# A change to a kernel

A Trainium2 kernel in Tile. Each change is traced through the code before it is run; then its result is given, and at the end why.

## The inputs

From the reference program:

~~~python
D_MODEL = 1024
BATCH = 1
SEQ = 1024
DEPTH = 1
CTX_LEN = 256
GRID_W = 64
GLA_HEADS = 4
GLA_DK = 128
GLA_DV = 256
GLA_KW = GLA_HEADS * GLA_DK
GLA_VW = GLA_HEADS * GLA_DV
GATE_RANK = 16
GATE_NORM = 16.0
CHUNK = 64
ROPE_BASE = 10000.0
POOL_WINDOWS = (2, 4, 8, 16)
POOL_GROUPS = 4
POOL_W = D_MODEL
POOL_GW = POOL_W // POOL_GROUPS
EPS = 1e-6
IN_SPLITS = (GLA_KW, GLA_KW, GLA_VW, GLA_VW, GATE_RANK, GATE_RANK, POOL_W, POOL_W, D_MODEL, D_MODEL)
D_IN = 2 * GLA_KW + 2 * GLA_VW + 2 * GATE_RANK + 2 * POOL_W + 2 * D_MODEL
kernel_name = "hybrid_gla_pool_prefix_dit"
_drawn_inputs = setup_inputs
def setup_inputs(seed: int = 0) -> dict:
    key = jax.random.key(seed)
    ks = jax.random.split(key, 24)
    f32 = jnp.float32
    nrm = lambda k, s, sc: jax.random.normal(k, s, f32) * sc
    return {
        "x": nrm(ks[0], (BATCH, SEQ, D_MODEL), 1.0),
        "c": nrm(ks[1], (BATCH, D_MODEL), 1.0),
        "ctx": nrm(ks[2], (BATCH, CTX_LEN, D_MODEL), 1.0),
        "c_ctx": nrm(ks[3], (D_MODEL,), 1.0),
        "w_mod": nrm(ks[4], (DEPTH, D_MODEL, 3 * D_MODEL), D_MODEL ** -0.5),
        "b_mod": nrm(ks[5], (DEPTH, 3 * D_MODEL), 0.01),
        "norm_g": 1.0 + nrm(ks[6], (DEPTH, D_MODEL), 0.1),
        "w_in": nrm(ks[7], (DEPTH, D_MODEL, D_IN), D_MODEL ** -0.5),
        "w_gate_up_f": nrm(ks[8], (DEPTH, GATE_RANK, GLA_KW), GATE_RANK ** -0.5),
        "b_gate_f": jax.random.uniform(ks[9], (DEPTH, GLA_KW), f32, 1.0, 5.0),
        "w_gate_up_b": nrm(ks[10], (DEPTH, GATE_RANK, GLA_KW), GATE_RANK ** -0.5),
        "b_gate_b": jax.random.uniform(ks[11], (DEPTH, GLA_KW), f32, 1.0, 5.0),
        "gla_norm_g": 1.0 + nrm(ks[12], (DEPTH, GLA_DV), 0.1),
        "w_pool": nrm(ks[13], (DEPTH, POOL_GROUPS, POOL_GW, POOL_GW), POOL_GW ** -0.5),
        "pool_scale": 1.0 + nrm(ks[14], (DEPTH, POOL_W), 0.1),
        "w_branch_a": nrm(ks[15], (DEPTH, GLA_VW, D_MODEL), GLA_VW ** -0.5),
        "w_branch_b": nrm(ks[16], (DEPTH, POOL_W, D_MODEL), POOL_W ** -0.5),
        "w_out": nrm(ks[17], (DEPTH, D_MODEL, D_MODEL), D_MODEL ** -0.5),
        "final_norm_g": 1.0 + nrm(ks[18], (D_MODEL,), 0.1),
    }
def setup_inputs(seed=0):
    import zlib
    import numpy as np
    out = dict(_drawn_inputs(seed))
    spreads = {}
    factors = {'b_mod': 4.914}
    for name, (base, spread) in spreads.items():
        noise = np.random.default_rng([zlib.crc32(name.encode()), seed]).standard_normal(out[name].shape)
        drawn = base * np.exp(spread * noise) if base else spread * noise
        out[name] = __import__('jax').numpy.asarray(drawn.astype(out[name].dtype))
    for name, factor in factors.items():
        out[name] = (out[name] * factor).astype(out[name].dtype)
    return out
~~~

## The kernel

This version passes the check below.

~~~python
from contextlib import ExitStack, nullcontext
import numpy as np
import concourse.bass as bass
import concourse.tile as tile
from concourse import mybir
from concourse._compat import with_exitstack
F32 = mybir.dt.float32
F32R = mybir.dt.float32r
U8 = mybir.dt.uint8
AF = mybir.ActivationFunctionType
ALU = mybir.AluOpType
P = 128
D = 1024
KT = D // P
L = 1024
LC = 256
NH = 4
HALF = 512
CPH = HALF // P
INV_NORM = 1.0 / 16.0
EPS = 1e-6
LEVELS = (64, 32, 16, 8, 4, 2, 1)
WINDOWS = (2, 4, 8, 16)
PAD = 8
O_Q, O_K, O_V, O_ZA, O_LR, O_UB, O_ZB, O_GA, O_GB = 0, 512, 1024, 2048, 3072, 3104, 4128, 5152, 6176
R_C, R_CC, R_BSH, R_BSC, R_NG, R_PS, R_BF, R_BB, R_GG, N_ROWS = 0, 8, 16, 24, 32, 40, 48, 52, 56, 58
C_ID, C_ONE, C_M, C_CNT, N_CONST = 0, 128, 256, 258, 284
BUFS = dict(h=32, wr=2, wh=4, wl=4, z=2, t8=1, lr=5, s2=8, sw=2, v=8, qk=8, bx=1, A=2, kt=2, S=6, S0=4, on=1,
            dec=4, r2=4)
BANKS = dict(pj=3, sc=2, o=1, st=1, tr=1)
@with_exitstack
def hybrid_kernel(ctx: ExitStack, tc: tile.TileContext, x, ctx_in, rows, w_mod, b_gate_row,
                  w_in, w_up_f, w_up_b, w_pool, w_a, w_b, w_out, fin_g, consts, masks, rope, out):
    nc = tc.nc
    sb = ctx.enter_context(tc.tile_pool(name="sb", bufs=1))
    ps = ctx.enter_context(tc.tile_pool(name="ps", bufs=1, space=bass.MemoryType.PSUM))
    dr = ctx.enter_context(tc.tile_pool(name="dr", bufs=1, space=bass.MemoryType.DRAM))
    n_tiles = [0]
    def T(tag, shape, dt=F32):
        n_tiles[0] += 1
        return sb.tile(shape, dt, name=f"{tag}_{n_tiles[0]}", tag=tag, bufs=BUFS[tag])
    def PT(tag):
        n_tiles[0] += 1
        return ps.tile([P, HALF], F32, name=f"p{tag}_{n_tiles[0]}", tag=tag, bufs=BANKS[tag])
    def const(name, shape, dt=F32):
        return sb.tile(shape, dt, name=name)
    def act(out, in_, func=AF.Copy, **kw):
        return nc.scalar.activation(out, in_, func, **kw)
    def tt(out, a, b, op):
        return nc.vector.tensor_tensor(out=out, in0=a, in1=b, op=op)
    def ts(out, a, s1, op0, s2=None, op1=None):
        if op1 is None:
            return nc.vector.tensor_scalar(out=out, in0=a, scalar1=s1, scalar2=None, op0=op0)
        return nc.vector.tensor_scalar(out=out, in0=a, scalar1=s1, scalar2=s2, op0=op0, op1=op1)
    def stt(out, a, s, b, op0, op1):
        return nc.vector.scalar_tensor_tensor(out=out, in0=a, scalar=s, in1=b, op0=op0, op1=op1)
    def mm(out, lhsT, rhs, start, stop):
        return nc.tensor.matmul(out, lhsT=lhsT, rhs=rhs, start=start, stop=stop)
    def load(out, in_):
        return nc.sync.dma_start(out=out, in_=in_)
    def split(hi, lo, src):
        act(hi, src)
        tt(lo, src, hi.bitcast(F32), ALU.subtract)
    def chunks(ap, n=P):
        return ap.rearrange("p (c n) -> p c n", n=n)
    cst = const("cst", [P, N_CONST])
    load(cst, consts)
    ident = cst[:, C_ID:C_ID + P]
    ones = cst[:, C_ONE:C_ONE + P]
    m_lo = cst[:, C_M:C_M + 1]
    m_sgn = cst[:, C_M + 1:C_M + 2]
    rows_sb = T("on", [N_ROWS, P])
    load(rows_sb, rows)
    cols = const("cols", [P, N_ROWS])
    pcol = PT("tr")
    nc.tensor.transpose(pcol[:, :N_ROWS], rows_sb, ident[:N_ROWS, :N_ROWS])
    silc = const("silc", [P, KT, 2])
    act(silc.rearrange("p k s -> p s k"), chunks(pcol[:, R_C:R_C + 16], KT), AF.Silu)
    act(cols, pcol[:, :N_ROWS])
    b1 = const("b1", [P, KT])
    ts(b1, cols[:, R_BSC:R_BSC + KT], 1.0, ALU.add)
    mhalf = const("mhalf", [P, 1])
    nc.vector.memset(mhalf, -0.5)
    msk = const("msk", [P, len(LEVELS), P], U8)
    pow_in = const("pow_in", [P, 10])
    rstd0 = const("rstd0", [P, 10])
    ssq = const("ssq", [P, 10, 2])
    junk = T("A", [P, HALF])
    xs = [None] * 10
    def load_x(t):
        tag = "S0" if t < 2 else "v" if t < 6 else "qk"
        loaded.append(t)
        src = ctx_in[t * P:(t + 1) * P] if t < 2 else x[(t - 2) * P:(t - 1) * P]
        xs[t] = [T(tag, [P, HALF]) for dh in range(2)]
        for dh in range(2):
            load(xs[t][dh], src[:, dh * HALF:(dh + 1) * HALF])
    def normalise(t):
        for dh in range(2):
            act(junk, xs[t][dh], AF.Square, accum_out=ssq[:, t, dh:dh + 1])
        tt(pow_in[:, t:t + 1], ssq[:, t, 0:1], ssq[:, t, 1:2], ALU.add)
        ts(pow_in[:, t:t + 1], pow_in[:, t:t + 1], 1.0 / D, ALU.mult, EPS, ALU.add)
        nc.gpsimd.tensor_tensor(out=rstd0[:, t:t + 1], in0=pow_in[:, t:t + 1], in1=mhalf, op=ALU.pow)
        for dh in range(2):
            ts(xs[t][dh], xs[t][dh], rstd0[:, t:t + 1], ALU.mult)
    def low_rank_weights():
        wraw = T("wr", [P, KT, 32])
        load(wraw, w_in[:, O_LR:O_LR + 32].rearrange("(k p) n -> p k n", p=P))
        wlh, wll = T("wh", [P, KT, 32], F32R), T("wl", [P, KT, 32], F32R)
        split(wlh, wll, wraw)
        wlr = T("z", [P, KT, 2, 2, 2, 16], F32R)
        for d in range(2):
            for part, srcw in enumerate((wlh, wll)):
                for rep in range(2):
                    act(wlr[:, :, d, part, rep, :], srcw[:, :, d * 16:(d + 1) * 16].bitcast(F32))
        wup = T("wr", [P, HALF])
        for rep in range(4):
            load(wup[rep * 16:(rep + 1) * 16], w_up_f)
            load(wup[64 + rep * 16:64 + (rep + 1) * 16], w_up_b)
        wup_hi, wup_lo = T("lr", [P, HALF], F32R), T("lr", [P, HALF], F32R)
        split(wup_hi, wup_lo, wup)
        return wlr, wup_hi, wup_lo
    sA = const("sA", [P, KT, 2])
    shA = const("shA", [P, KT, 2])
    pmt = PT("o")
    sil4 = const("sil4", [P, KT, 4])
    nc.gpsimd.memset(sil4, 0.0)
    act(sil4[:, :, 0:2], silc)
    cs4 = const("cs4", [P, KT, 4], F32R)
    split(cs4[:, :, 0:2], cs4[:, :, 2:4], silc)
    def modulate(kt, t0, n, c, ptag):
        pt = PT(ptag)
        for i in range(n // P):
            nc.tensor.transpose(pt[:, i * P:(i + 1) * P],
                                xs[t0 + i][kt // 4][:, (kt % 4) * P:(kt % 4 + 1) * P], ident)
        return pt[:, :n], sA[:, kt, c:c + 1], shA[:, kt, c:c + 1]
    hH = [[None] * KT for _ in range(2)]
    hL = [[None] * KT for _ in range(2)]
    def split_rows(kt, t0, n, c, hi, lo):
        pt, sc_c, sh_c = modulate(kt, t0, n, c, ("sc", "pj")[kt % 2])
        hf = T("s2", [P, n])
        if kt % 2:
            act(hf, pt, AF.Identity, scale=sc_c, bias=sh_c)
            act(hi, hf)
        else:
            act(hi, pt, AF.Identity, scale=sc_c, bias=sh_c)
            ts(hf, pt, sc_c, ALU.mult, sh_c, ALU.add)
        tt(lo, hf, hi.bitcast(F32), ALU.subtract)
    def latent_rows(g, kts):
        for kt in kts:
            hH[g][kt], hL[g][kt] = T("h", [P, HALF], F32R), T("h", [P, HALF], F32R)
            split_rows(kt, 2 + g * 4, HALF, 0, hH[g][kt], hL[g][kt])
    hcH, hcL = [None] * KT, [None] * KT
    def context_rows():
        for kt in range(KT):
            if kt % 2 == 0:
                hc2, lc2 = T("S", [P, 2, LC], F32R), T("v", [P, 2, LC], F32R)
            hcH[kt], hcL[kt] = hc2[:, kt % 2, :], lc2[:, kt % 2, :]
            split_rows(kt, 0, LC, 1, hcH[kt], hcL[kt])
    token_tiles = [2, 3, 4, 5, 0, 1, 6, 7, 8, 9]
    loaded = []
    for b in range(4):
        s_, half_ = b % 2, b // 2
        c0 = s_ * D + half_ * HALF
        pm = PT("st" if b % 2 else "tr")
        if b == 2:
            wlr, wup_hi, wup_lo = low_rank_weights()
        for kt in range(KT):
            w = T("h", [P, HALF])
            load(w, w_mod[kt * P:(kt + 1) * P, c0:c0 + HALF])
            if kt % 2 == 1 and token_tiles and b * KT + kt in (1, 3, 5, 7, 17, 19, 21, 23, 25, 27):
                load_x(token_tiles.pop(0))
                normalise(loaded[-1])
            if kt % 2 == 0:
                mm(pm[:4], sil4[:, kt, :], w, kt == 0, kt == KT - 1)
                continue
            hi, lo = T("wh", [P, HALF], F32R), T("wl", [P, HALF], F32R)
            split(hi, lo, w)
            mm(pm[:4], cs4[:, kt, :], hi, kt == 0, False)
            mm(pm[:4], cs4[:, kt, :], lo, False, kt == KT - 1)
        mrow = T("on", [4, HALF])
        act(mrow, pm[:4])
        for i in range(4):
            nc.tensor.transpose(pmt[:, b * 16 + i * 4:b * 16 + i * 4 + 4], mrow[:, i * P:(i + 1) * P], ident[:4, :4])
        mv = chunks(pmt[:, b * 16:b * 16 + 16], 4)
        ks = slice(half_ * 4, half_ * 4 + 4)
        col4 = lambda ap: chunks(ap, 1).to_broadcast([P, 4, 2])
        if s_ == 0:
            tt(shA[:, ks, :], mv[:, :, 2:4], col4(cols[:, R_BSH + half_ * 4:R_BSH + half_ * 4 + 4]), ALU.add)
            tt(shA[:, ks, :], shA[:, ks, :], mv[:, :, 0:2], ALU.add)
        else:
            tt(sA[:, ks, :], mv[:, :, 2:4], col4(b1[:, ks]), ALU.add)
            tt(sA[:, ks, :], sA[:, ks, :], mv[:, :, 0:2], ALU.add)
            tt(sA[:, ks, :], sA[:, ks, :], col4(cols[:, R_NG + half_ * 4:R_NG + half_ * 4 + 4]), ALU.mult)
        if b == 1:
            latent_rows(0, range(4))
    for t in token_tiles:
        load_x(t)
    for t in token_tiles:
        normalise(t)
    ahead = [False]
    def wslot(src, shape, col_scale=None):
        _, nk, n = shape
        per = HALF // n
        parts = []
        with tc.high_priority() if ahead[0] else nullcontext():
            raw = T("wr", shape)
            load(raw, src)
            if col_scale is not None:
                tt(raw, raw, col_scale.rearrange("p (k n) -> p k n", k=1).to_broadcast(shape), ALU.mult)
            for k0 in range(0, nk, per):
                kn = min(per, nk - k0)
                hi, lo = T("wh", [P, kn, n], F32R), T("wl", [P, kn, n], F32R)
                split(hi, lo, raw[:, k0:k0 + kn, :])
                parts += [(hi[:, i, :], lo[:, i, :]) for i in range(kn)]
        return parts
    def wcols(w, c0, n=P):
        return w[:, c0:c0 + n].rearrange("(k p) n -> p k n", p=P)
    def wquad(w, c0, col_scale=None):
        parts = []
        for kh in range(2):
            src = w[kh * HALF:(kh + 1) * HALF, c0:c0 + 256]
            parts += wslot(src.rearrange("(k p) n -> p k n", p=P), [P, 4, 256], col_scale)
        return parts
    def proj_t(w, rhs_hi, rhs_lo, n):
        pt = PT("pj")
        nk = len(w)
        for k in range(nk):
            whi, wlo = w[k]
            mm(pt[:, :n], whi, rhs_hi[k], k == 0, False)
            mm(pt[:, :n], whi, rhs_lo[k], False, False)
            mm(pt[:, :n], wlo, rhs_hi[k], False, k == nk - 1)
        return pt
    def proj_n(w, lhs_hi, lhs_lo, tok):
        pt = PT("pj")
        for k in range(KT):
            whi, wlo = w[k]
            mm(pt[:, :256], lhs_hi[k][:, tok], whi, k == 0, False)
            mm(pt[:, :256], lhs_hi[k][:, tok], wlo, False, False)
            mm(pt[:, :256], lhs_lo[k][:, tok], whi, False, k == KT - 1)
        return pt
    R = [None] * 3
    def low_rank(seg, rh, rl):
        n = LC if seg == 0 else HALF
        pt = PT("pj")
        for k in range(KT):
            wl_k = wlr[:, k].rearrange("p d a r n -> p (d a r n)")
            mm(pt[:, :n], wl_k, rh[k], k == 0, False)
            mm(pt[:, :n], wl_k, rl[k], False, k == KT - 1)
        hi_t, t_t = T("sw", [P, HALF], F32R), T("sw", [P, HALF])
        act(hi_t[:, :n], pt[:, :n])
        act(t_t[:, :n], pt[:, :n], scale=m_lo)
        R[seg] = T("lr", [P, HALF], F32R)
        stt(R[seg][:, :n], hi_t[:, :n].bitcast(F32), m_sgn, t_t[:, :n], ALU.mult, ALU.add)
    def gate_in(pt, h, d, seg, n):
        rr = R[seg][64 * d:64 * d + 64, :n]
        for i, w in enumerate((wup_hi, wup_lo)):
            mm(pt, w[64 * d:64 * d + 64, h * P:(h + 1) * P], rr, i == 0, i == 1)
        return cols[:, R_BF + 4 * d + h:R_BF + 4 * d + h + 1]
    def scan(out, src, init):
        nc.vector.tensor_tensor_scan(out=out, data0=ones[:, :out.shape[-1]], data1=src, initial=init,
                                     op0=ALU.mult, op1=ALU.add)
    S0 = [None] * NH
    def ctx_gates():
        e = [T("z", [P, 2, 2, LC]) for _ in range(2)]
        xm = T("bx", [P, 2, 2, 2, LC])
        xm = [xm[:, i] for i in range(2)]
        for h in range(NH):
            pt = PT("o")
            for d in range(2):
                pd = pt[:, d * LC:(d + 1) * LC]
                bcol = gate_in(pd, h, d, 0, LC)
                act(e[h // 2][:, h % 2, d, :], pd, AF.Abs, bias=bcol)
                ts(xm[h // 2][:, h % 2, d, :], pd, bcol, ALU.add, 0.0, ALU.min)
        for t in e:
            act(t, t, AF.Exp, scale=-1.0)
        for t in e:
            act(t, t, AF.Ln, bias=1.0)
        for h in range(NH):
            ls, eh = xm[h // 2][:, h % 2], e[h // 2][:, h % 2]
            tt(ls, ls, eh, ALU.subtract)
            for c in range(2):
                c0, c1 = c * P, (c + 1) * P
                scan(eh[:, 0, c0:c1], ls[:, 0, c0:c1], eh[:, 0, c0 - 1:c0] if c else 0.0)
            scan(eh[:, 1, 1:P], ls[:, 1, 0:P - 1], 0.0)
            scan(eh[:, 1, P:LC], ls[:, 1, P - 1:LC - 1], eh[:, 1, P - 1:P])
        for t in e:
            nc.gpsimd.memset(t[:, :, 1, 0:1], 0.0)
        return [e[h // 2][:, h % 2] for h in range(NH)]
    def transpose_k(src, tag):
        pt = PT("tr")
        for i in range(CPH):
            nc.tensor.transpose(pt[:, i * P:(i + 1) * P], src[i], ident)
        kT = T(tag, [P, CPH, P])
        act(kT, chunks(pt))
        return kT
    def ctx_k(wk):
        kc = T("s2", [P, LC])
        act(kc, proj_t(wk, hcH, hcL, LC)[:, :LC])
        return kc
    def ctx_v(wv):
        vc = T("S", [P, 2, 256])
        for t in range(2):
            act(vc[:, t, :], proj_n(wv, hcH, hcL, slice(t * P, (t + 1) * P))[:, :256])
        return vc
    def weights_k(h):
        return wslot(wcols(w_in, O_K + h * P), [P, KT, P])
    def weights_v(h):
        return wquad(w_in, O_V + h * 256)
    def ctx_state(h, kc, vc):
        bc, xc = e_ctx[h][:, 0, :], e_ctx[h][:, 1, :]
        kk = T("kt", [P, 2, LC])
        tt(kk[:, 0, :], bc[:, LC - 1:LC].to_broadcast([P, LC]), bc, ALU.subtract)
        act(kk[:, 0, :], kk[:, 0, :], AF.Exp, scale=INV_NORM)
        act(kk[:, 1, :], xc, AF.Exp, scale=INV_NORM)
        tt(kk, kk, kc.rearrange("p (d n) -> p d n", d=1).to_broadcast([P, 2, LC]), ALU.mult)
        kT = transpose_k([kk[:, d, t * P:(t + 1) * P] for d in range(2) for t in range(2)], "on")
        pt = PT("st")
        for d in range(2):
            for c in range(2):
                mm(pt[:, d * 256:(d + 1) * 256], kT[:, d * 2 + c, :], vc[:, c, :], c == 0, c == 1)
        S0[h] = T("S0", [P, 2, 256])
        act(S0[h], chunks(pt, 256))
    def rope_apply(pt, hf, scale):
        q = T("qk", [P, HALF])
        act(q, pt, scale=scale)
        sw = T("sw", [P, HALF])
        for a in range(2):
            for b in range(2):
                o = a * 64 + b * 32
                i = a * 64 + (1 - b) * 32
                load(sw[o:o + 32], q[i:i + 32])
        sl = slice(hf * HALF, (hf + 1) * HALF)
        tt(q, q, cosT[:, sl], ALU.mult)
        tt(sw, sw, sinT[:, sl], ALU.mult)
        tt(q, q, sw, ALU.add)
        return q
    def head_v(h, st):
        wv = weights_v(h)
        for t in range(8):
            if t % 2 == 0:
                vt = T("v", [P, 2, 256])
            pt = proj_n(wv, hH[t // CPH], hL[t // CPH], slice((t % CPH) * P, (t % CPH + 1) * P))
            act(vt[:, t % 2, :], pt[:, :256])
            st["v"].append(vt[:, t % 2, :])
        return wv
    def head_k(h, st):
        wk = weights_k(h)
        for hf in range(2):
            st["k"][hf] = rope_apply(proj_t(wk, hH[hf], hL[hf], HALF), hf, 1.0)
        return wk
    def head_q(h, st):
        wq = wslot(wcols(w_in, O_Q + h * P), [P, KT, P])
        for hf in range(2):
            st["q"][hf] = rope_apply(proj_t(wq, hH[hf], hL[hf], HALF), hf, float(P) ** -0.5)
    def new_head():
        return {"q": [None, None], "k": [None, None], "v": []}
    DEC_OFF = {2: 0, 4: 256, 8: 384, 16: 448, 32: 480, 64: 496, 128: 504}
    N_DEC = 508
    def outer(t, n):
        return t.rearrange("p (g f n) -> p g f n", f=4, n=n)[:, :, 0:4:3, :]
    def inner(t, n):
        return t.rearrange("p (g f n) -> p g f n", f=4, n=n)[:, :, 1:3, :]
    def level(t, hl):
        t = t.rearrange("p n d -> p (n d)").rearrange("p (g x) -> p g x", x=4 * hl)[:, :, 1:4 * hl - 1]
        return t.rearrange("p g (s r) -> p g s r", s=2)[:, :, :, 0:2 * hl - 1:2]
    def gates(h):
        both = T("bx", [P, 2, 2, HALF])
        e, one = [both[:, hf] for hf in range(2)], [None, None]
        for hf in (1, 0):
            one[hf] = [T("s2", [P, HALF]) for _ in range(2)]
            for d in range(2):
                pt = PT(('o', 'tr', 'sc', 'sc')[2 * hf + d])
                bcol = gate_in(pt, h, d, hf + 1, HALF)
                for t in range(2):
                    a = 0 if d != t else 1
                    src = chunks(pt, 2)[:, :, t:t + 1]
                    act(chunks(e[hf][:, a, :], 2)[:, :, t:t + 1], src, AF.Abs, bias=bcol)
                    ts(chunks(one[hf][a], 2)[:, :, t:t + 1], src, bcol, ALU.add, 0.0, ALU.min)
        act(both, both, AF.Exp, scale=-1.0)
        act(both, both, AF.Ln, bias=1.0)
        for hf in (1, 0):
            for a in range(2):
                tt(one[hf][a], one[hf][a], e[hf][:, a, :], ALU.subtract)
            src = one[hf]
            for hl in (2, 4, 8, 16, 32, 64, 128):
                n = HALF // hl
                dst = [e[hf][:, a, DEC_OFF[hl]:DEC_OFF[hl] + n] for a in range(2)]
                for a in range(2):
                    tt(dst[a].rearrange("p (g f n) -> p g f n", f=2, n=1), outer(src[a], 1), inner(src[1 - a], 1),
                       ALU.add)
                src = dst
        for hf in (1, 0):
            for a in range(2):
                act(one[hf][a], one[hf][a], AF.Exp, scale=INV_NORM)
        act(both[:, :, :, :N_DEC], both[:, :, :, :N_DEC], AF.Exp, scale=INV_NORM)
        return one, e
    def level_scores(hl, A, q, k):
        pl = PT("sc")
        n = P // (2 * hl)
        for c in range(CPH):
            mm(pl[:, c * P:(c + 1) * P], k[:, c * P:(c + 1) * P], level(q, hl)[:, c * n:(c + 1) * n], True, True)
        li = LEVELS.index(hl)
        nc.vector.copy_predicated(A, msk[:, li:li + 1, :].to_broadcast([P, CPH, P]), chunks(pl))
    def double_q(hl, t, dec):
        t = level(t, hl)
        dec = dec.rearrange("p (g s n) -> p g s n", s=2, n=1)[:, :, ::-1, :]
        tt(t, t, dec.to_broadcast([P, HALF // (2 * hl), 2, hl]), ALU.mult)
    def double_k(hl, cur, rest, dec):
        shape = [P, HALF // (4 * hl), 2, hl]
        new = T("s2", [P, HALF])
        (nc.vector.tensor_copy if hl < 1 else act)(inner(new, hl), inner(rest, hl))
        tt(outer(new, hl), outer(cur, hl), inner(dec, 1).to_broadcast(shape), ALU.mult)
        tt(inner(rest, hl), inner(cur, hl), outer(dec, 1).to_broadcast(shape), ALU.mult)
        return new
    def head_scores(h, st, decays):
        one, e = decays
        res = [None, None]
        for hf in (1, 0):
            q, k = st["q"][hf], st["k"][hf]
            A = T("A", [P, CPH, P])
            pd = PT("sc")
            for c in range(CPH):
                cs = slice(c * P, (c + 1) * P)
                mm(pd[:, cs], k[:, cs], q[:, cs], True, True)
            stt(A, chunks(pd), 2.0, ident.rearrange("p (c n) -> p c n", c=1).to_broadcast([P, CPH, P]),
                ALU.mult, ALU.mult)
            qd = T("z", [P, L + 2 * PAD])[:, :L].rearrange("p (n d) -> p n d", d=2)
            q2 = q.rearrange("p (g s n) -> p g s n", s=2, n=1)
            tt(level(qd, 1), q2, one[hf][0].rearrange("p (g s n) -> p g s n", s=2, n=1), ALU.mult)
            tt(qd.rearrange("p (g s) d -> p g (s d)", s=2)[:, :, 0:4:3], chunks(q, 2), chunks(one[hf][1], 2), ALU.mult)
            ck = k
            dec = one[hf]
            for hl in LEVELS[::-1]:
                level_scores(hl, A, qd, ck)
                ck = double_k(hl, ck, k, dec[0])
                double_q(hl, qd, dec[1])
                dec = [e[hf][:, a, DEC_OFF[2 * hl]:DEC_OFF[2 * hl] + HALF // (2 * hl)] for a in range(2)]
            dc = T("dec", [P, 2, CPH])
            act(dc, e[hf][:, :, DEC_OFF[P]:N_DEC])
            by_chunk = []
            for c in range(CPH):
                cs, o = slice(c * P, (c + 1) * P), c % 2
                by_chunk.append((qd[:, cs, 0], qd[:, cs, 1], (ck, k)[o][:, cs], (k, ck)[o][:, cs],
                                 dc[:, 1 - o, c:c + 1], dc[:, o, c:c + 1]))
            res[hf] = A, list(zip(*by_chunk))
        return res
    def gla(h, st, decays):
        v = st["v"]
        ST = [T("S", [P, 2, 256]) for _ in range(6)]
        slots = [t[:, i, :] for t in ST for i in range(2)]
        Sb = slots[:7] + [S0[h][:, 1, :]]
        Sf = [S0[h][:, 0, :]] + slots[7:11] + slots[:3]
        scores = head_scores(h, st, decays)
        for hf in (1, 0):
            _, (_, _, _, kb, _, db) = scores[hf]
            kT = transpose_k(kb, "kt")
            for c in range(CPH - 1, -1, -1):
                ch = hf * CPH + c
                if ch == 0:
                    continue
                if c % 2 == 1:
                    pt = chunks(PT("st"), 256)
                mm(pt[:, c % 2, :], kT[:, c, :], v[ch], True, True)
                stt(Sb[ch - 1], Sb[ch], db[c], pt[:, c % 2, :], ALU.mult, ALU.add)
        for hf in range(2):
            A, (qf, qb, kf, _, df, _) = scores[hf]
            kT = transpose_k(kf, "kt")
            for c in range(CPH):
                ch = hf * CPH + c
                if ch == 7:
                    continue
                if c % 2 == 0:
                    pt = chunks(PT("st"), 256)
                mm(pt[:, c % 2, :], kT[:, c, :], v[ch], True, True)
                stt(Sf[ch + 1], Sf[ch], df[c], pt[:, c % 2, :], ALU.mult, ALU.add)
            for cp in range(2):
                po = chunks(PT(('o', 'sc', 'tr', 'o')[2 * hf + cp]), 256)
                on = T(('sw', 'sw', 'A', 'on')[2 * hf + cp], [P, 2, 256])
                r2 = T("r2", [P, 3, 2])
                for j in range(2):
                    c = cp * 2 + j
                    ch = hf * CPH + c
                    mm(po[:, j, :], A[:, c, :], v[ch], True, False)
                    mm(po[:, j, :], qf[c], Sf[ch], False, False)
                    mm(po[:, j, :], qb[c], Sb[ch], False, True)
                    act(on[:, j, :], po[:, j, :], AF.Square, accum_out=r2[:, 0, j:j + 1])
                ts(r2[:, 1, :], r2[:, 0, :], 1.0 / 256, ALU.mult, EPS, ALU.add)
                nc.gpsimd.tensor_tensor(out=r2[:, 2, :], in0=r2[:, 1, :], in1=mhalf.to_broadcast([P, 2]), op=ALU.pow)
                for j in range(2):
                    act(on[:, j, :], po[:, j, :], scale=r2[:, 2, j:j + 1])
                c0 = hf * CPH + cp * 2
                load(o_dram[h][c0:c0 + 2].rearrange("c p n -> p c n"), on)
    msk_f = T("bx", [P, len(LEVELS), P])
    load(msk_f, masks)
    nc.vector.tensor_copy(msk, msk_f)
    rope_t = T("t8", [P, 2, L])
    load(rope_t, rope)
    cosT, sinT = rope_t[:, 0, :], rope_t[:, 1, :]
    latent_rows(0, range(4, KT))
    low_rank(1, hH[0], hL[0])
    context_rows()
    low_rank(0, hcH, hcL)
    latent_rows(1, range(0, KT))
    low_rank(2, hH[1], hL[1])
    e_ctx = ctx_gates()
    st = new_head()
    wk = head_k(0, st)
    kc = ctx_k(wk)
    head_q(0, st)
    decays = gates(0)
    wv = head_v(0, st)
    ctx_state(0, kc, ctx_v(wv))
    ahead[0] = True
    for h in range(1, NH):
        ctx_state(h, ctx_k(weights_k(h)), ctx_v(weights_v(h)))
    o_dram = [dr.tile([KT, P, 256], F32, name=f"o{h}") for h in range(NH)]
    ga_dram = [dr.tile([P, L], F32, name=f"ga{i}") for i in range(2 * NH)]
    for h in range(NH):
        gla(h, st, decays)
        if h + 1 < NH:
            st = new_head()
            decays = gates(h + 1)
            head_k(h + 1, st)
            head_q(h + 1, st)
            head_v(h + 1, st)
    def pool_gate(g):
        zb = [[None, None], [None, None]]
        for m in range(2):
            wz = wslot(wcols(w_in, O_ZB + g * 256 + m * P), [P, KT, P])
            for hf in range(2):
                zb[m][hf] = T("qk", [P, HALF])
                act(zb[m][hf], proj_t(wz, hH[hf], hL[hf], HALF), AF.Silu)
        return zb
    OPS = ("R11", "T2", "T3", "T1", "R21", "T4", "R22")
    gb_dram = [{n: dr.tile([P, HALF], F32, name=f"gb{g}_{n}") for n in OPS} for g in range(4)]
    cnt0 = [C_CNT + sum(WINDOWS[:g]) - g for g in range(4)]
    def pool_pad():
        u = T("t8", [P, 2, L + 2 * PAD])
        nc.gpsimd.memset(u[:, :, :PAD], 0.0)
        nc.gpsimd.memset(u[:, :, PAD + L:], 0.0)
        return u
    def pool_u(g):
        u = pool_pad()
        for m in range(2):
            wu = wslot(wcols(w_in, O_UB + g * 256 + m * P), [P, KT, P])
            for hf in range(2):
                act(u[:, m, PAD + hf * HALF:PAD + (hf + 1) * HALF], proj_t(wu, hH[hf], hL[hf], HALF))
        return u
    def pool_diff(g, u):
        w = WINDOWS[g]
        half = w // 2
        s = [T("z", [P, L + 2 * PAD]) for _ in range(2)]
        a, b = 1, PAD + L + 7
        tt(s[0][:, a:b], u[:, a - 1:b - 1], u[:, a:b], ALU.add)
        cur, step = 0, 1
        while step * 2 < w:
            a, b = a + step, b - step
            tt(s[1 - cur][:, a:b], s[cur][:, a - step:b - step], s[cur][:, a + step:b + step], ALU.add)
            cur, step = 1 - cur, step * 2
        sv = s[cur][:, PAD:PAD + L]
        for c0, n, t0 in ((cnt0[g], half, 0), (cnt0[g] + half, half - 1, L - half + 1)):
            if n:
                tt(sv[:, t0:t0 + n], sv[:, t0:t0 + n], cst[:, c0:c0 + n], ALU.mult)
        stt(sv, sv, 1.0 / w, u[:, PAD:PAD + L], ALU.mult, ALU.subtract)
        res = []
        for hf in range(2):
            res.append((T("s2", [P, HALF], F32R), T("s2", [P, HALF], F32R)))
            split(*res[hf], sv[:, hf * HALF:(hf + 1) * HALF])
        return res
    def block_values(g, r11, r12, r22, r21):
        dst = gb_dram[g]
        load(dst["R11"], r11)
        load(dst["R22"], r22)
        load(dst["R21"], r21)
        tt(r11, r12, r11, ALU.subtract)
        load(dst["T1"], r11)
        tt(r12, r22, r12, ALU.subtract)
        load(dst["T3"], r12)
        tt(r22, r22, r11, ALU.subtract)
        load(dst["T2"], r22)
        tt(r21, r21, r22, ALU.subtract)
        load(dst["T4"], r21)
    def pool_mix(g, d, zb):
        wp = wslot(w_pool[g].rearrange("(k p) n -> p k n", p=P), [P, 2, 256])
        for m in range(2):
            kt = 2 * g + m
            wpm = [tuple(t[:, m * P:(m + 1) * P] for t in pair) for pair in wp]
            for hf in range(2):
                pt = proj_t(wpm, [d[i][hf][0] for i in range(2)], [d[i][hf][1] for i in range(2)], HALF)
                z_ = zb[m][hf]
                stt(z_, pt, cols[:, R_PS + kt:R_PS + kt + 1], z_, ALU.mult, ALU.mult)
        block_values(g, zb[0][0], zb[0][1], zb[1][1], zb[1][0])
    half_tile = {}
    def slot2(tag, dt=F32R):
        if tag in ("t8", "bx"):
            if (tag, dt) in half_tile:
                row = half_tile.pop((tag, dt))[:, 1, :]
            else:
                half_tile[tag, dt] = T(tag, [P, 2, L + (2 * PAD if tag == "t8" else 0)], dt)
                row = half_tile[tag, dt][:, 0, :]
            return row[:, :HALF], row[:, HALF:L]
        if tag == "z":
            big = T("z", [P, L + 2 * PAD], dt)
            return big[:, :HALF], big[:, HALF:L]
        return T(tag, [P, HALF], dt), T(tag, [P, HALF], dt)
    def half(ap, hf):
        return ap[:, hf * HALF:(hf + 1) * HALF]
    def f(t):
        return t.bitcast(F32)
    def block_operands(o, val):
        def put(n, v):
            if n not in o:
                o[n] = slot2(tags[n])
                split(*o[n], v)
        r11, r12, r22, r21, tags = val
        put("R11", r11)
        tt(r11, r12, r11, ALU.subtract)
        tt(r12, r22, r12, ALU.subtract)
        put("R22", r22)
        tt(r22, r22, r11, ALU.subtract)
        put("R21", r21)
        tt(r21, r21, r22, ALU.subtract)
        for n, v in (("T2", r22), ("T3", r12), ("T1", r11), ("T4", r21)):
            put(n, v)
        return o
    def operands_h(g, tags, temps):
        k0, k1 = 2 * g, 2 * g + 1
        o = {"R11": (hH[0][k0], hL[0][k0]), "R21": (hH[0][k1], hL[0][k1]), "R22": (hH[1][k1], hL[1][k1])}
        val = [T(t, [P, HALF]) for t in temps]
        for v, (hf, kt) in zip(val, ((0, k0), (1, k0), (1, k1), (0, k1))):
            tt(v, f(hH[hf][kt]), f(hL[hf][kt]), ALU.add)
        return block_operands(o, val + [tags])
    def operands_dram(src, tags):
        o = {}
        for n in OPS:
            raw = T("qk", [P, HALF])
            load(raw, src[n])
            o[n] = slot2(tags[n])
            split(*o[n], raw)
        return o
    n_pieces = [0]
    piece_tag = ["h"]
    def block_weights(w, c0):
        raw = [T("wr", [P, 4, 256]) for _ in range(2)]
        for j in range(2):
            load(raw[j], w[:, c0:c0 + 256].rearrange("(g j p) n -> j p g n", j=2, p=P)[j])
        (l11, l21), (l12, l22) = [(r[:, :, :P], r[:, :, P:]) for r in raw]
        def piece():
            n_pieces[0] += 1
            th, tl = (("wh", "wl"), ("wh", "wl"), (piece_tag[0],) * 2)[n_pieces[0] % 3]
            return T(th, [P, 4, P], F32R), T(tl, [P, 4, P], F32R)
        res = {}
        def put(n, v):
            res[n] = piece()
            split(*res[n], v)
        put("L11", l11)
        s1 = T("on", [P, 4, P])
        tt(s1, l21, l22, ALU.add)
        tt(l21, l11, l21, ALU.subtract)
        tt(l11, s1, l11, ALU.subtract)
        put("S2", l11)
        put("S3", l21)
        put("S1", s1)
        put("L12", l12)
        tt(l12, l12, l11, ALU.subtract)
        put("L22", l22)
        put("S4", l12)
        return res
    PRODUCTS = (("L11", "R11"), ("S2", "T2"), ("S3", "T3"), ("S1", "T1"), ("L12", "R21"), ("L22", "T4"), ("S4", "R22"))
    BANK_CYCLE = ("pj", "sc", "pj", "sc", "pj")
    n_banks = [0]
    def block_product(w, c0, ops, outs, post, by_rows=False, pre=None):
        with tc.high_priority():
            wt = block_weights(w, c0)
        if pre:
            pre()
        (o11, o12), (o21, o22) = outs
        def part(pt, i, g):
            (a_hi, a_lo), (x_hi, x_lo) = wt[PRODUCTS[i][0]], ops[g][PRODUCTS[i][1]]
            mm(pt, a_hi[:, g, :], x_hi, g == 0, False)
            mm(pt, a_hi[:, g, :], x_lo, False, False)
            mm(pt, a_lo[:, g, :], x_hi, False, g == 3)
        def take(pt, i):
            if i == 0:
                act(o11, pt)
            elif i == 1:
                tt(o12, o11, pt, ALU.add)
            elif i == 2:
                tt(o21, o12, pt, ALU.add)
            elif i == 3:
                tt(o22, o21, pt, ALU.add)
                tt(o12, o12, pt, ALU.add)
                post(1, 1)
            elif i == 4:
                tt(o11, o11, pt, ALU.add)
                post(0, 0)
            elif i == 5:
                tt(o21, o21, pt, ALU.add)
                post(1, 0)
            else:
                tt(o12, o12, pt, ALU.add)
                post(0, 1)
        if by_rows:
            banks = [PT(t) for t in ("pj", "pj", "pj", "sc", "sc", "o", "st")]
            for g in range(4):
                for i in range(7):
                    part(banks[i], i, g)
            for i in range(7):
                take(banks[i], i)
            return
        for i in range(7):
            n_banks[0] += 1
            pt = PT(BANK_CYCLE[n_banks[0] % 5])
            for g in range(4):
                part(pt, i, g)
            take(pt, i)
    h_tags = {"T2": ["v"] * 4, "T3": ["lr", "lr", "S0", "S0"], "T1": ["S", "S", "S", "A"], "T4": ["bx", "bx", "kt", "sw"]}
    h_ops = []
    order = (1,0,2,3)
    def pool_gate_blocks(g, by_rows=False):
        outs = [[T("qk", [P, HALF]) for _ in range(2)] for _ in range(2)]
        block_product(w_in, O_ZB + g * 256, h_ops, outs,
                      lambda m, hf: act(outs[m][hf], outs[m][hf], AF.Silu), by_rows)
        return outs
    def pool_u_blocks(g, by_rows=False):
        u = pool_pad()
        outs = [[u[:, m, PAD + hf * HALF:PAD + (hf + 1) * HALF] for hf in range(2)] for m in range(2)]
        block_product(w_in, O_UB + g * 256, h_ops, outs, lambda m, hf: None, by_rows)
        return u
    def add_h_ops():
        k = len(h_ops)
        h_ops.append(operands_h(k, {n: t[k] for n, t in h_tags.items()},
                                ("A", "A", "sw", "sw") if k < 3 else ("wh", "wh", "wl", "wl")))
    def out_tiles(tag="s2"):
        return [[T(tag, [P, HALF]) for _ in range(2)] for _ in range(2)]
    sg_dram = [[dr.tile([P, L], F32, name=f"sg{i}_{m}") for m in range(KT)] for i in range(2)]
    def gate_pair(i, mp, tag="s2"):
        outs = out_tiles(tag)
        def post(m, hf):
            act(outs[m][hf], outs[m][hf], AF.Sigmoid)
            load(half(sg_dram[i][2 * mp + m], hf), outs[m][hf])
        block_product(w_in, (O_GB, O_GA)[i] + mp * 256, h_ops, outs, post)
    zb, d, u, h = {}, {}, {}, range(4)
    u[0] = pool_u(order[0])
    zb[0] = pool_gate(order[0])
    d[0] = [pool_diff(order[0], u[0][:, m, :]) for m in range(2)]
    u[1] = pool_u(order[1])
    for _ in range(4):
        add_h_ops()
    pool_mix(order[0], d[0], zb[0])
    d[1] = [pool_diff(order[1], u[1][:, m, :]) for m in range(2)]
    u[2] = pool_u_blocks(order[2])
    zb[1] = pool_gate_blocks(order[1])
    pool_mix(order[1], d[1], zb[1])
    zb[2] = pool_gate_blocks(order[2])
    d[2] = [pool_diff(order[2], u[2][:, m, :]) for m in range(2)]
    pool_mix(order[2], d[2], zb[2])
    u[3] = pool_u_blocks(order[3])
    zb[3] = pool_gate_blocks(order[3])
    d[3] = [pool_diff(order[3], u[3][:, m, :]) for m in range(2)]
    gate_pair(0, 0, "h")
    pool_mix(order[3], d[3], zb[3])
    piece_tag[0] = "qk"
    def release_order(tags):
        return [tags[n][g] for n in OPS for g in range(4)]
    def op_tags(lists):
        return {n: [lists[g][i] for g in range(4)] for i, n in enumerate(OPS)}
    freed = release_order(dict(h_tags, R11=["h"] * 4, R21=["h"] * 4, R22=["h"] * 4))
    b_tags = op_tags([["h"] * 4 + ["t8"] * 2 + ["z"], freed[:7], freed[7:14], freed[14:21]])
    spare = freed[21:]
    mb_dram = [dr.tile([P, L], F32, name=f"mb{m}") for m in range(KT)]
    gate = T("z", [P, L + 2 * PAD])[:, :D]
    nc.gpsimd.memset(gate, 0.0)
    load(gate[0:1, :], b_gate_row)
    def gb_operands(g):
        return operands_dram(gb_dram[g], {n: b_tags[n][g] for n in OPS})
    def gated_heads(h):
        outs, o_in = out_tiles(), {}
        def pre():
            for m, hf in ((1, 1), (0, 0), (1, 0), (0, 1)):
                o_in[m, hf] = T("qk", [P, CPH, P])
                load(o_in[m, hf], o_dram[h][hf * CPH:(hf + 1) * CPH, :, m * P:(m + 1) * P].rearrange("c p n -> p c n"))
        def post(m, hf):
            act(outs[m][hf], outs[m][hf], AF.Silu)
            pt = PT(('tr', 'o', 'st', 'sc')[2 * m + hf])
            for c in range(CPH):
                nc.tensor.transpose(pt[:, c * P:(c + 1) * P], o_in[m, hf][:, c, :], ident)
            stt(outs[m][hf], pt, cols[:, R_GG + m:R_GG + m + 1], outs[m][hf], ALU.mult, ALU.mult)
            load(half(ga_dram[2 * h + m], hf), outs[m][hf])
        block_product(w_in, O_ZA + h * 256, h_ops, outs, post, False, pre)
    gb_ops = []
    for h in range(NH):
        gated_heads(h)
    for i in range(2):
        for mp in range(4):
            if (i, mp) != (0, 0):
                gate_pair(i, mp)
            if (i, mp) == (1, 1):
                gb_ops.append(gb_operands(0))
    gb_ops += [gb_operands(g) for g in range(1, 4)]
    def pool_out(mp):
        outs, sg = out_tiles(), {}
        def pre():
            for m, hf in ((1, 1), (0, 0), (1, 0), (0, 1)):
                sg[m, hf] = T("qk", [P, HALF])
                load(sg[m, hf], half(sg_dram[0][2 * mp + m], hf))
        def post(m, hf):
            tt(outs[m][hf], outs[m][hf], sg[m, hf], ALU.mult)
            load(half(mb_dram[2 * mp + m], hf), outs[m][hf])
        block_product(w_b, mp * 256, gb_ops, outs, post, mp == 0, pre)
    for mp in range(4):
        pool_out(mp)
    freed = release_order(b_tags)
    ga_tags, rest = spare + freed[:9], freed[9:]
    mb_tags, rest = rest[:2], rest[2:]
    gaH = [[None] * KT for _ in range(2)]
    gaL = [[None] * KT for _ in range(2)]
    for kt in range(KT):
        for hf in range(2):
            pair = slot2(ga_tags[2 * kt + hf])
            raw = T("qk", [P, HALF])
            load(raw, half(ga_dram[kt], hf))
            split(*pair, raw)
            gaH[hf][kt], gaL[hf][kt] = pair
    merged = []
    for m in range(KT):
        o = [T("s2", [P, HALF]) for _ in range(2)] if m < 4 else slot2(rest.pop(0), F32)
        wy = wslot(wcols(w_a, m * P), [P, KT, P])
        mb = slot2(mb_tags[m % 2], F32)
        for hf in range(2):
            sg = T("qk", [P, HALF])
            load(sg, half(sg_dram[1][m], hf))
            load(mb[hf], half(mb_dram[m], hf))
            tt(o[hf], sg, proj_t(wy, gaH[hf], gaL[hf], HALF), ALU.mult)
            tt(o[hf], o[hf], mb[hf], ALU.add)
        merged.append(o)
        if m < 4:
            for kt in (2 * m, 2 * m + 1):
                for hf in range(2):
                    wgt = T("qk", [P, HALF])
                    load(wgt, half(w_mod[kt * P:(kt + 1) * P, 2 * D:], hf))
                    stt(half(gate, hf), wgt, silc[:, kt, 0:1], half(gate, hf), ALU.mult, ALU.add)
        elif m == 4:
            for hf in range(2):
                pt = PT("tr")
                mm(pt, ones, half(gate, hf), True, True)
                act(half(gate, hf), pt)
    mH = [[None] * KT for _ in range(2)]
    mL = [[None] * KT for _ in range(2)]
    for m in range(KT):
        for hf in range(2):
            mH[hf][m], mL[hf][m] = slot2(ga_tags[2 * m + hf])
            split(mH[hf][m], mL[hf][m], merged[m][hf])
    rest += mb_tags
    y = [slot2(rest.pop(0), F32) for t in range(KT)]
    for t in range(KT):
        for dh in range(2):
            load(y[t][dh], x[t * P:(t + 1) * P, dh * HALF:(dh + 1) * HALF])
    fg = T("z", [P, L + 2 * PAD])[:, :D]
    load(fg, fin_g.partition_broadcast(P))
    yss = const("yss", [P, KT, 4])
    yst = const("yst", [P, KT, 3])
    def finish(t, yv, fgv):
        ts(yst[:, t, 1:2], yss[:, t, 3:4], 1.0 / D, ALU.mult, yst[:, t, 0:1], ALU.add)
        nc.gpsimd.tensor_tensor(out=yst[:, t, 2:3], in0=yst[:, t, 1:2], in1=mhalf, op=ALU.pow)
        tt(yv, yv, fgv, ALU.mult)
        for dh in range(2):
            if dh:
                act(y[t][dh], y[t][dh], scale=yst[:, t, 2:3])
            else:
                ts(y[t][dh], y[t][dh], yst[:, t, 2:3], ALU.mult)
            load(out[t * P:(t + 1) * P, dh * HALF:(dh + 1) * HALF], y[t][dh])
    for c in range(4):
        cs = slice(c * 256, (c + 1) * 256)
        wo = wquad(w_out, c * 256, gate[:, cs])
        for t in range(KT):
            hf = t // CPH
            pt = proj_n(wo, mH[hf], mL[hf], slice((t % CPH) * P, (t % CPH + 1) * P))
            yv = y[t][c // 2][:, (c % 2) * 256:(c % 2 + 1) * 256]
            tt(yv, yv, pt[:, :256], ALU.add)
            sq = T("s2", [P, 256])
            act(sq, yv, AF.Square, accum_out=yss[:, t, c:c + 1])
            if c < 3:
                tt(yv, yv, fg[:, cs], ALU.mult)
            if c == 2:
                nc.vector.tensor_reduce(out=yst[:, t, 0:1], in_=yss[:, t, :3], op=ALU.add, axis=mybir.AxisListType.X)
                ts(yst[:, t, 0:1], yst[:, t, 0:1], 1.0 / D, ALU.mult, EPS, ALU.add)
            if c == 3:
                finish(t, yv, fg[:, cs])
def shape_constants():
    cst = np.zeros((P, N_CONST), np.float32)
    cst[:, C_ID:C_ID + P] = np.eye(P)
    cst[:, C_ONE:C_ONE + P] = 1.0
    lo_row = (np.arange(P) // 16) % 2
    cst[:, C_M] = lo_row
    cst[:, C_M + 1] = 1 - 2 * lo_row
    c0 = C_CNT
    for w in WINDOWS:
        h = w // 2
        cst[:, c0:c0 + h] = w / (np.arange(h) + h)
        t = np.arange(L - h + 1, L)
        cst[:, c0 + h:c0 + w - 1] = w / (L - t + h)
        c0 += w - 1
    i = np.arange(P)
    masks = np.zeros((P, len(LEVELS), P), np.float32)
    for n, h in enumerate(LEVELS):
        same = (i[:, None] // (2 * h)) == (i[None, :] // (2 * h))
        other = (i[:, None] // h) != (i[None, :] // h)
        masks[:, n, :] = same & other
    nf = 32
    freqs = (np.float32(10000.0) ** (-np.arange(nf, dtype=np.float32) / nf)).astype(np.float32)
    t = np.arange(L)
    row, col = (t // 64).astype(np.float32), (t % 64).astype(np.float32)
    rope = np.zeros((P, 2, L), np.float32)
    for a, pos in enumerate((row, col)):
        ang = (pos[None, :] * freqs[:, None]).astype(np.float32)
        for b in range(2):
            sl = slice(a * 64 + b * 32, a * 64 + b * 32 + 32)
            rope[sl, 0] = np.cos(ang)
            rope[sl, 1] = np.sin(ang) * (1 if b else -1)
    return cst, masks, rope
def kernel(**inputs):
    import concourse.bacc as bacc
    from concourse.bass_utils import run_bass_kernel_spmd
    def get(name):
        return np.ascontiguousarray(inputs[name])
    b_mod = get("b_mod")[0]
    rows = np.concatenate([
        get("c").reshape(8, P), get("c_ctx").reshape(8, P), b_mod[:2 * D].reshape(16, P),
        get("norm_g").reshape(8, P), get("pool_scale").reshape(8, P), get("b_gate_f").reshape(4, P),
        get("b_gate_b").reshape(4, P), get("gla_norm_g").reshape(2, P)], axis=0)
    cst, masks, rope = shape_constants()
    arrays = {
        "x": get("x")[0], "ctx": get("ctx")[0], "rows": rows, "w_mod": get("w_mod")[0],
        "b_gate_row": np.ascontiguousarray(b_mod[2 * D:]).reshape(1, D), "w_in": get("w_in")[0],
        "w_up_f": get("w_gate_up_f")[0], "w_up_b": get("w_gate_up_b")[0], "w_pool": get("w_pool")[0],
        "w_a": get("w_branch_a")[0], "w_b": get("w_branch_b")[0], "w_out": get("w_out")[0],
        "fin_g": get("final_norm_g"), "consts": cst, "masks": masks, "rope": rope,
    }
    nc = bacc.Bacc("TRN2", target_bir_lowering=False, num_devices=1)
    args = [nc.dram_tensor(n, a.shape, mybir.dt.from_np(a.dtype), kind="ExternalInput").ap()
            for n, a in arrays.items()]
    args.append(nc.dram_tensor("out", (L, D), F32, kind="ExternalOutput").ap())
    with tile.TileContext(nc) as tc:
        hybrid_kernel(tc, *args)
    r = run_bass_kernel_spmd(nc, [arrays], core_ids=[0])
    return r.results[0]["out"].reshape(1, L, D)
~~~

## The check

Each version is built for the chip and then run in the instruction-level simulator with its race detector on. The run must end, and the outputs must be finite and agree with the reference within bounds. A version can fail by a data race, a semaphore race, a deadlock, NaN or inf, wrong values, a read of memory that it has not written, or a refusal by the build. The simulator fills memory that was never written with NaN and refuses most reads of bytes that still belong to an earlier tile. Tile gives a tile its slot at its first write; tiles of one tag take their slots in the order in which the code first writes them, while other ready work may be reordered; a deadlock over slots is found when the kernel is built.

## Change 1, to the kernel above

~~~diff
--- before.py
+++ after.py
@@ -396,9 +396,13 @@
         return one, e
     def level_scores(hl, A, q, k):
         pl = PT("sc")
-        n = P // (2 * hl)
+        n, hc = P // (2 * hl), P // 2
         for c in range(CPH):
-            mm(pl[:, c * P:(c + 1) * P], k[:, c * P:(c + 1) * P], level(q, hl)[:, c * n:(c + 1) * n], True, True)
+            for r in range(2):
+                cols_, k0 = (c * P + (1 - r if hl == hc else r) * hc), c * P + r * hc
+                ql = level(q, hl)
+                ql = ql[:, c:c + 1, 1 - r, :] if hl == hc else ql[:, c * n + r * n // 2:c * n + (r + 1) * n // 2]
+                mm(pl[r * hc:(r + 1) * hc, cols_:cols_ + hc], k[:, k0:k0 + hc], ql, True, True)
         li = LEVELS.index(hl)
         nc.vector.copy_predicated(A, msk[:, li:li + 1, :].to_broadcast([P, CPH, P]), chunks(pl))
     def double_q(hl, t, dec):
~~~

### Trace

1. The single hunk lies in `level_scores`. It adds `hc = P // 2` = 64. Each 128×128 matmul per chunk `c` becomes two 64×64 matmuls, `r` = 0, 1. It touches the `sc` PSUM tile `pl` (partitions `r*64:(r+1)*64`, columns from `cols_`), the columns of `k` from `k0`, and slices of `level(q, hl)`. Pool tags, tile shapes and the `copy_predicated` line are unchanged.

2. Layout of `level`. The flattened `qd` holds token t, direction d at position 2t+d. A group of 2·hl tokens spans x = 4·hl, cut to `1:4*hl-1`, split into s = 2 rows of 2·hl−1 and stepped by 2. The shape is [P, 512/(2hl), 2, hl], so index (g, s, i) is token g·2hl + s·hl + i. In the old output, partition is the key token and column is the query token, both in chunk order.

3. Slices for hl < 64.
- hl = 1: n = 64. `r * n // 2` parses as (r·n)//2. c=0, r=0 takes groups 0:32, tokens 0..63, with `cols_` 0 and `k0` 0. c=0, r=1 takes groups 32:64, tokens 64..127, with `cols_` 64 and `k0` 64. c=3, r=1 takes groups 224:256, within the 256 groups, with `cols_` = `k0` = 448.
- hl = 8: n = 8. c=2, r=1 takes groups 20:24, tokens 320..383, and `cols_` = 320.
- hl = 32: n = 2. c=3, r=1 takes group 7:8, tokens 448..511.

In each case the moving operand has 64 elements and the diagonal 64×64 blocks are written.

4. Slices for hl = 64. n = 1 and `level` is [P, 4, 2, 64]. c=0, r=0: keys 0..63, `ql[:, 0:1, 1, :]` is queries 64..127, `cols_` = 64. c=0, r=1: keys 64..127, queries 0..63, `cols_` = 0. c=3, r=0: `cols_` 448, `k0` 384. These are the off-diagonal blocks, each in its own query columns.

5. Does the mask select only written blocks? The line is `masks[:, n, :] = same & other`. For h ≤ 32, `same` needs equal i//(2h) with 2h ≤ 64, so both tokens lie in one 64-half, which is the diagonal block. For h = 64, `same` is always true and `other` picks different halves, which is the off-diagonal block. Every element that lands in `A` equals the old dot product over 128 partitions, so the values hold.

6. Operand legality. `lhsT` is [128, 64] fp32 in SBUF from partition 0. The output starts at PSUM partition 0 or 64. The Trainium skill, "TensorE: Matmul & The Clock Gate", states that the output's start partition gives the column tile, at 0/32/64/96. Both matmuls use the full 128 rows, so no two row tiles share the bank, and column tiles on disjoint partitions may share it. Each matmul has `start=True, stop=True` and overwrites its own elements. A later `start` clears bits, not data, so earlier blocks survive.

7. What does the reader cover? `copy_predicated(A, msk..., chunks(pl))` names all of `pl`: 128 partitions × 512 columns. Under the name of this `pl`, only 8 blocks of 64×64 are written, half the tile. On the first call (h=0, hf=1, hl=1, since `LEVELS[::-1]` starts at 1), partitions 0..63 of columns 64..127 are not written, nor partitions 64..127 of columns 0..63. The same gap appears in every chunk. No memset of `pl` is added.

8. Whose bytes are those? `BANKS` gives `sc=2`. Both banks already served earlier tiles: `modulate` with tag "sc" for even `kt` wrote them with 512 columns in `latent_rows`. `gates(0)` took two `sc` tiles for hf=1, and `pd = PT("sc")` comes just before in `head_scores`. The first `pl` therefore sits in a bank whose unwritten half still belongs to an earlier tile. The access pattern of the source operand spans those bytes whatever the mask holds, and the simulator refuses most reads of bytes that still belong to an earlier tile. The mask only stops those values from reaching `A`.

9. Ordering. Tile orders the vector read after the eight matmuls on `pl` by its tile dependencies, and the next `sc` tile waits for the slot's release. The same number of `sc` tiles is taken in the same order, so no new slot cycle forms. No semaphores are written by hand.

10. Weighing. Indices, shapes and selected values agree with the old code (steps 3–5), and the matmuls are legal (step 6). NaN cannot reach `A`, because the masked elements are not copied. The fault in steps 7–8 occurs on every schedule, at the first `copy_predicated` of head 0. A pass would need the read check to skip masked-off source elements, which the printed lines do not show. The forecast is a refused read of another tile's PSUM bytes.

Verdict before the run: it reads memory that it has not written, or goes out of bounds (chance of passing: 14 in 100).

### Result

The version read memory that it had not written, or went out of bounds.

~~~text
RuntimeError: Attempt to read data for psum tensor psc_360_1800 (id: 75) accessed memory that's potentially conflicting with
  - psc_241_1019 (line 44, id: 44)
~~~

## Trying a fix

Steps 7 and 8 found it: psc_360_1800 (id 75) is an `sc` tile read as `pl`, and psc_241_1019 (id 44) is the earlier `sc` tile whose bytes remain. The repair must confine `copy_predicated` to the written blocks; zeroing `pl` would add writes that the mask discards.

~~~diff
--- before.py
+++ after.py
@@ -405,5 +405,9 @@
                 mm(pl[r * hc:(r + 1) * hc, cols_:cols_ + hc], k[:, k0:k0 + hc], ql, True, True)
         li = LEVELS.index(hl)
-        nc.vector.copy_predicated(A, msk[:, li:li + 1, :].to_broadcast([P, CPH, P]), chunks(pl))
+        for r in range(2):
+            s = 1 - r if hl == hc else r
+            rs, cs = slice(r * hc, (r + 1) * hc), slice(s * hc, (s + 1) * hc)
+            nc.vector.copy_predicated(A[rs, :, cs], msk[rs, li:li + 1, cs].to_broadcast([hc, CPH, hc]),
+                                      chunks(pl)[rs, :, cs])
     def double_q(hl, t, dec):
         t = level(t, hl)
~~~

Each copy now reads 64 partitions by four runs of 64 columns, exactly the blocks written for that `r`, at level 64 too. The mask is zero elsewhere, so `A` keeps its values. No tile or bank is added. The remaining risks are how `copy_predicated` takes a strided mask from partition 64, and a later fault that the refused read hid; both seem small. Chance of passing: 86 in 100.

The patched version passed the check.

The run confirms that reading just the written blocks satisfies the check; the patched version was not run on a chip. It cures the fault that the check reported: the read no longer names unwritten bytes, and the 64×64 matmuls stay. By the code, `A` gets the same values with either form of the copy. Each call of `level_scores` now issues two copies in place of one. "must confine" is too strong: by the code, a memset of `pl` before its matmuls is another place to mend, untested.

## Why change 1 failed

The deciding rule belongs to the check, whose text says that most reads of bytes still belonging to an earlier tile are refused; the message shows that a mask does not exempt this one. Before the change, `mm(pl[:, c * P:(c + 1) * P], ...)` wrote every element of `pl`, so the full read was safe. By the code, `same & other` is zero on the unwritten blocks, so stale values never reach `A` and only the checker objects (not run on a chip).

The trace in hindsight. Steps 7 and 8 decided it. Step 8's claim that the source is checked "whatever the mask holds" rested on the check's stated rule, which does not mention masks. The result settles it, and with it the doubt left in step 10: masked-off source elements are not skipped. The patched version keeps the same 64×64 matmuls and passes, which supports steps 3 to 6 for the build and the simulator; on a chip they are not run. The trace named no second fault, and the patched run showed none.

To carry over. When a change shrinks what is written into a tile, here by matmuls into a reused PSUM slot, compare the written region with the full access pattern of each reader. A mask on `copy_predicated` does not narrow the read that the simulator checks.
